# A change to a kernel

A Trainium2 kernel in raw Bass. Each change is traced through the code before it is run; then its result is given, and at the end why.

## The inputs

From the reference program:

~~~python
D_MODEL = 1024
BATCH = 1
SEQ = 512
DEPTH = 2
PLE_DIM = 256
A_HEADS = 8
A_HEAD_DIM = 64
IDX_HEADS = 4
IDX_DIM = 64
TOPK_MAX = 256
B_HEADS = 8
B_NOPE = 64
B_ROPE = 32
B_V = 64
Q_LORA = 384
KV_LORA = 256
C_CH = 512
CONV_W = 31
N_BRANCH = 3
BRANCH_W = 512
FF = (8 * D_MODEL + 3 * 256 - 1) // (3 * 256) * 256
ROPE_THETA = 10000.0
Q_BLOCK = 128
LN_EPS = 1e-5
RMS_EPS = 1e-6
ALPHA = (2 * DEPTH) ** 0.25
OUT_SCALE = (8 * DEPTH) ** -0.25
IN_SIZES = (A_HEADS * A_HEAD_DIM, A_HEAD_DIM, A_HEAD_DIM,
            IDX_HEADS * IDX_DIM, IDX_DIM, IDX_HEADS,
            Q_LORA, KV_LORA, B_ROPE,
            2 * C_CH,
            N_BRANCH * D_MODEL)
IN_SPLITS = tuple(int(v) for v in np.cumsum(IN_SIZES)[:-1])
N_IN = int(sum(IN_SIZES))
kernel_name = "hybrid_dsa_mla_conformer_deepnorm"
_drawn_inputs = setup_inputs
def setup_inputs(seed: int = 0) -> dict:
    key = jax.random.key(seed)
    ks = jax.random.split(key, 24)
    f32 = jnp.float32
    nrm = lambda k, shp, sc: jax.random.normal(k, shp, f32) * sc
    L, D = DEPTH, D_MODEL
    offset = jax.random.randint(ks[2], (BATCH, 1), 0, SEQ, dtype=jnp.int32)
    return {
        "x": nrm(ks[0], (BATCH, SEQ, D), 1.0),
        "p": nrm(ks[1], (DEPTH, BATCH, SEQ, PLE_DIM), 1.0),
        "positions": offset + jnp.arange(SEQ, dtype=jnp.int32)[None, :],
        "w_in": nrm(ks[3], (L, D, N_IN), D ** -0.5),
        "b_gate": nrm(ks[4], (L, N_BRANCH, D), 0.02),
        "q_norm_g": 1.0 + nrm(ks[5], (L, Q_LORA), 0.02),
        "w_uq": nrm(ks[6], (L, Q_LORA, B_HEADS * (B_NOPE + B_ROPE)), Q_LORA ** -0.5),
        "kv_norm_g": 1.0 + nrm(ks[7], (L, KV_LORA), 0.02),
        "w_ukv": nrm(ks[8], (L, KV_LORA, B_HEADS * (B_NOPE + B_V)), KV_LORA ** -0.5),
        "conv_w": nrm(ks[9], (L, CONV_W, C_CH), CONV_W ** -0.5),
        "conv_b": nrm(ks[10], (L, C_CH), 0.02),
        "conv_ln_g": 1.0 + nrm(ks[11], (L, C_CH), 0.02),
        "conv_ln_b": nrm(ks[12], (L, C_CH), 0.02),
        "w_branch": nrm(ks[13], (L, N_BRANCH, BRANCH_W, D), BRANCH_W ** -0.5 * OUT_SCALE),
        "w_out": nrm(ks[14], (L, D, D), D ** -0.5 * OUT_SCALE),
        "ln1_g": 1.0 + nrm(ks[15], (L, D), 0.02),
        "ln1_b": nrm(ks[16], (L, D), 0.02),
        "w_ffn_in": nrm(ks[17], (L, D, 2 * FF), D ** -0.5),
        "w_ffn_out": nrm(ks[18], (L, FF, D), FF ** -0.5 * OUT_SCALE),
        "w_ple_gate": nrm(ks[19], (L, D, D), D ** -0.5),
        "w_ple_proj": nrm(ks[20], (L, PLE_DIM, D), PLE_DIM ** -0.5 * OUT_SCALE),
        "ln2_g": 1.0 + nrm(ks[21], (L, D), 0.02),
        "ln2_b": nrm(ks[22], (L, D), 0.02),
    }
def setup_inputs(seed=0):
    import zlib
    import numpy as np
    out = dict(_drawn_inputs(seed))
    spreads = {}
    factors = {'b_gate': 8.0,
     'q_norm_g': 8.0,
     'w_uq': 3.286,
     'kv_norm_g': 8.0,
     'conv_b': 8.0,
     'conv_ln_g': 8.0,
     'conv_ln_b': 8.0}
    for name, (base, spread) in spreads.items():
        noise = np.random.default_rng([zlib.crc32(name.encode()), seed]).standard_normal(out[name].shape)
        drawn = base * np.exp(spread * noise) if base else spread * noise
        out[name] = __import__('jax').numpy.asarray(drawn.astype(out[name].dtype))
    for name, factor in factors.items():
        out[name] = (out[name] * factor).astype(out[name].dtype)
    return out
~~~

## The kernel

This version passes the check below. Parts that the changes do not touch are left out, as marked.

~~~python
from contextlib import ExitStack
import numpy as np
import concourse.bass as bass
from concourse import mybir
ALU = mybir.AluOpType
ACT = mybir.ActivationFunctionType
F32 = mybir.dt.float32
F32R = mybir.dt.float32r
I32 = mybir.dt.int32
P = 128
D = 1024
S = 512
L = 2
NT = S // P
DK = D // P
# ... lines 16 to 25 left out
FK = FF // P
# ... lines 27 to 37 left out
C_CKV = C_CQ + QL
C_KR = C_CKV + KVL
# ... lines 40 to 45 left out
TOKEN_GROUPS = [("idx", 452, 2, 4), ("cq", 416, 2, 4), ("ckv", 256, 4, 2), ("qa", 512, 2, 4)]
# ... lines 47 to 54 left out
T_BR = T_GATE + GATES
T_OUT = T_BR + 12
T_PP = T_OUT + DK
T_R = T_PP + 4
NR, NG = 2, DK // 2
NS = NG + FK - NR
T_S = T_R + 2 * NR
# ... lines 62 to 65 left out
TILE = 1024
LEAD = 3
WS = 4
# ... lines 69 to 98 left out
SELECT_LATE = SELECT[6 * SELECT_FRONT:]
# ... lines 100 to 169 left out
RING = 2 * WS
KH = DK // 2
FFN_UNITS = []
for _j in range(NS):
    FFN_UNITS += [("a11", _j), ("s3", _j)] + ([("s4", _j - 1)] if _j else [])
    FFN_UNITS += [("s2", _j), ("a12", _j), ("a22", _j), ("s1", _j)]
FFN_UNITS.append(("s4", NS - 1))
UNIT_AT = {u: i for i, u in enumerate(FFN_UNITS)}
NU = len(FFN_UNITS)
LOW_UNITS = [u for u in FFN_UNITS if u[0] not in ("a11", "a12", "a22")]
LOW_UNIT_AT = {u: i for i, u in enumerate(LOW_UNITS)}
NLOW = len(LOW_UNITS)
PRODUCT = {"a11": ("x", 0, 0), "a12": ("x", KH, 0), "s4": ("x", KH, HALF), "s1": ("t", 0, 0), "s3": ("t", 1, 0),
           "s2": ("t", 2, 0), "a22": ("t", 3, 0)}
A_BANK, E_BANK, B_BANK, G_BANK, S1_BANK, S2_BANK, S4_BANK = (0, 1), 2, 3, 4, 5, 6, 7
R_BANKS = ((2, 3), (1, 4))
T3, T2, T4, T1 = 1, 2, 3, 0
# ... lines 187 to 198 stand in the diff
        if kind not in ("a11", "a12", "a22"):
            dve.append((i - 4 + 0.5, ("low", i)))
    for j in range(NS):
        at = {kind: UNIT_AT[(kind, j)] for kind in PRODUCT}
        late = 1 if j < NG else 0
        act += [(at["a11"] + 1, ("m1", j)), (at["s3"] + 1, ("m7", j)), (at["s2"] + 1, ("u2", j)),
                (at["a12"] + 2 + late, ("th first", j)), (at["s4"] + 1, ("th second", j))]
        if j >= NG:
# ... lines 207 to 218 stand in the diff
def raw_count(t):
    if t < T_S + 4:
        return t // 2 + 1
    if t < T_FO:
        return T_S // 2 + (t - T_S) // 4 + 1
    return T_S // 2 + NS // 2 + (t - T_FO) // 2 + 1
# ... lines 225 to 246 left out
        self.engine, self.semaphore, self.base, self.n = engine, semaphore, 0, 0
# ... lines 248 to 252 left out
    def wait(self, back=0):
# ... lines 254 to 256 left out
def build(nc, x_t, ple_t, pos, freq, weights, params, out):
    with ExitStack() as ctx:
# ... lines 259 to 261 left out
        def sem(name):
            return ctx.enter_context(nc.semaphore(name))
        xh = sb("xh", 0, [P, DK, S], F32R)
        xl = sb("xl", 16384, [P, DK, S], F32R)
        wraw = sb("wraw", 32768, [P, 2, TILE])
        wh = sb("wh", 40960, [P, WS, TILE], F32R)
        wl = sb("wl", 57344, [P, WS, TILE], F32R)
# ... lines 269 to 354 left out
        psum = ctx.enter_context(nc.psum_tensor("banks", [P, 8, 512], F32))
        raw_loaded = [sem("raw_loaded0"), sem("raw_loaded1")]
        hi_ready, lo_ready, tile_used = sem("hi_ready"), sem("lo_ready"), sem("tile_used")
# ... lines 358 to 393 left out
            sem("z_ready"), sem("x_high"), sem("x_ready"), sem("z_full"))
        mean_copied, scale_copied, centered_out, scaled_out = (
            sem("mean_copied"), sem("scale_copied"), sem("centered_out"), sem("scaled_out"))
        p_high, p_low, pp_out, gated, h_done, ffn_th, ffn_s, ffn_high = (
            sem("p_high"), sem("p_low"), sem("pp_out"), sem("gated"), sem("h_done"), sem("ffn_th"), sem("ffn_s"),
# ... lines 399 to 404 stand in the diff
        sum1, sum3, sum2, sum4 = sem("sum1"), sem("sum3"), sem("sum2"), sem("sum4")
        m1_copied, m7_copied, u2_copied = sem("m1_copied"), sem("m7_copied"), sem("u2_copied")
        c11_ready, c21_ready, c22_ready = sem("c11_ready"), sem("c21_ready"), sem("c22_ready")
        th_first, th_second, product_first, product_second, high_first, high_second = (
            sem("th_first"), sem("th_second"), sem("product_first"), sem("product_second"), sem("high_first"),
# ... lines 410 to 422 left out
        def raw_tile(j, c):
            return wraw2[c][:] if j % 2 else wraw[:, c, :]
        def raw_unit(kind, j):
# ... lines 426 to 428 left out
                return raw_tile(j, 1)[:, 0:HT] if kind == "a11" else raw_tile(j, 1)[:, HT:TILE]
            if kind == "s3":
                return ring(wl_raw, UNIT_AT[("s3", j)])
            return psum[:, {"s1": S1_BANK, "s2": S2_BANK, "s4": S4_BANK}[kind], :]
# ... lines 433 to 439 left out
        def _(sp):
            for t in range(2):
                sp.dma_start(wraw[:, t, :], weights[t]).then_inc(raw_loaded[t], 16)
                for j in range(2 * t, DK if t else 2):
                    sp.dma_start(u[:, j], x_t[:, j]).then_inc(x_loaded[j], 16)
            sp.wait_ge(first_low, 1)
            def load(t, tile):
                sp.wait_ge(lo_ready, tile - 1)
                sp.dma_start(wraw[:, t, :], weights[bass.ds(tile, 1)].rearrange("a p n -> (a p) n")).then_inc(
# ... lines 449 to 454 stand in the diff
                first = layer * TILES
                with sp.Fori(first // 2 + (layer == 0), (first + T_S) // 2 + 1) as m:
                    for t in range(2):
                        load(t, m * 2 + t)
                for j in range(1, NS + 1):
                    for c in range(2):
                        load_block(j, c, layer, first + T_S + 2 * j + c)
                with sp.Fori((first + T_S) // 2 + NS + 1, (first + TILES) // 2) as m:
                    for t in range(2):
                        load(t, m * 2 + t)
            for k, j in enumerate(OUT_ORDER):
                sp.wait_ge(z_full, k + 1)
                sp.dma_start(out[:, j], u[:, j]).then_inc(out_stored, 16)
            sp.wait_ge(out_stored, 16 * DK)
        @block.gpsimd
        def _(pool):
# ... lines 471 to 481 left out
            def low(t, first):
                pool.wait_ge(hi_ready, first + (t + 1))
                nc.gpsimd.tensor_tensor(wl[:, t % WS, :], wraw[:, t % 2, :], wh[:, t % WS, :].bitcast(F32),
                                        ALU.subtract).then_inc(lo_ready, 1)
            pool.wait_ge(hi_ready, 1)
            nc.gpsimd.tensor_tensor(wl[:, 0, FIRST:TILE], wraw[:, 0, FIRST:TILE], wh[:, 0, FIRST:TILE].bitcast(F32),
                                    ALU.subtract).then_inc(lo_ready, 1)
            for k in range(1, WS):
                low(k, 0)
            def tiles(layer, a, b):
                with pool.Fori(layer * TILES // WS + a // WS, layer * TILES // WS + b // WS) as i:
                    for k in range(WS):
                        low(k, i * WS)
            def tap(layer, k):
                product, acc, h, w = yb[:, 2], yb[:, 3], hconv[:, 0, k:k + S], column("cw", k)
# ... lines 497 to 502 left out
                nc.gpsimd.tensor_scalar(product, h, w, None, ALU.mult).then_inc(product_ready, 1)
                pool.wait_ge(product_ready, at)
                nc.gpsimd.tensor_tensor(acc, acc, product, ALU.add).then_inc(tapped, 1)
            def add_blocks(total, block, layer, j, ready, base, done):
                pool.wait_ge(ready, base + (j + 1))
# ... lines 508 to 510 left out
            for layer in range(L):
                first = layer * TILES
                pool.sem_inc(passed, 1)
                tiles(layer, WS if layer == 0 else 0, T_GATE)
                for t in range(T_GATE, T_OUT):
# ... lines 516 to 518 left out
                    if t in V_LOW_AT:
                        n = V_LOW_AT[t]
                        pool.wait_ge(v_high, layer * BH + (n + 1))
                        nc.gpsimd.tensor_tensor(ukv_r[:, :, n * P + BN:n * P + P], ukv[:, :, n * P + BN:n * P + P],
                                                ukv_r[:, :, n * P:n * P + BN].bitcast(F32),
                                                ALU.subtract).then_inc(v_low, 1)
# ... lines 525 to 530 left out
                    if t == KA_LOW_AT:
                        pool.wait_ge(ka_high, layer + 1)
                        nc.gpsimd.tensor_tensor(ka_l[:], ka_t[:], ka_h[:].bitcast(F32),
                                                ALU.subtract).then_inc(ka_ready, 1)
                        pool.wait_ge(va_high, layer + 1)
                        nc.gpsimd.tensor_tensor(idx_r[:, :, G_VA:G_VA + AD], h_idx[:, :, G_VA:G_VA + AD],
                                                idx_r[:, :, G_VA - AD:G_VA].bitcast(F32),
                                                ALU.subtract).then_inc(va_low, 1)
# ... lines 539 to 541 left out
                    if t == T_BR + 1:
                        for c in range(4):
                            pool.wait_ge(y_high, layer * 12 + (c + 1))
                            nc.gpsimd.tensor_tensor(yl[1][:, c], yb[:, c], yh[1][:, c].bitcast(F32),
                                                    ALU.subtract).then_inc(yb_low, 1)
                    if t == T_BR + 3:
# ... lines 548 to 559 stand in the diff
            pool.wait_ge(u_ready, L * 16 + 2)
            pool.wait_ge(mean_copied, 1)
            for j in POOL_OUT:
                nc.gpsimd.tensor_tensor(u[:, j], u[:, j], sq[1][:, 0], ALU.subtract).then_inc(centered_out, 1)
            pool.wait_ge(scale_copied, 1)
# ... lines 565 to 571 left out
        for g, (name, ncol, nk, tiles) in enumerate(TOKEN_GROUPS):
            col[g] = sum(n for gg, (nm, n, _, _) in enumerate(TOKEN_GROUPS) if gg < g and nm == name)
            for k in range(tiles):
# ... lines 575 to 580 left out
        def _(act):
            act.dma_start(posi, pos).then_inc(tables_in, 16)
            act.dma_start(rope_tmp[:, 0, 0:48], freq).then_inc(tables_in, 16)
            for s in (ssq_ready, warmed):
                act.sem_inc(s, START)
# ... lines 586 to 588 left out
            def high(t, first):
                act.wait_ge(tile_used, first + (max(t - WS + 1, 0) + START))
                act.wait_ge(raw_loaded[t % 2], 16 * (first // TILES * RAWS + raw_count(t)))
                nc.scalar.activation(wh[:, t % WS, :], wraw[:, t % 2, :], ACT.Copy).then_inc(hi_ready, 1)
            def gate(t, first, bank, dst, bias, done):
                act.wait_ge(tile_used, first + (t + 1 + START))
                nc.scalar.activation(dst, psum[:, bank, :], ACT.Tanh, scale=0.5, bias=bias).then_inc(done, 1)
            def attention(layer, first):
                units, turns = layer * UNITS, layer * TURNS
                def arrived(kind, n, part=""):
                    act.wait_ge(turned, turns + (TURN_AT[(kind, n, part)] + 1))
# ... lines 600 to 699 left out
            def input_high(j):
                act.wait_ge(x_loaded[j], 16)
                nc.scalar.activation(xh[:, j], u[:, j], ACT.Copy).then_inc(x_high, 1)
            act.wait_ge(raw_loaded[0], 16)
            nc.scalar.activation(wh[:, 0, 0:FIRST], wraw[:, 0, 0:FIRST], ACT.Copy).then_inc(first_high, 1)
            input_high(0)
            nc.scalar.activation(wh[:, 0, FIRST:TILE], wraw[:, 0, FIRST:TILE], ACT.Copy).then_inc(hi_ready, 1)
# ... lines 707 to 714 left out
            for layer in range(L):
                first = layer * TILES
                for kind, n in FRONT:
                    if kind == "first half":
                        continue
                    if kind == "tile":
# ... lines 721 to 732 left out
                        if n in tile_group:
                            g, k = tile_group[n]
                            name, ncol, _, tiles = TOKEN_GROUPS[g]
# ... lines 736 to 810 left out
                act.wait_ge(tile_used, first + (T_OUT + START))
# ... lines 812 to 834 left out
                for j in range(DK):
                    norm_high(layer, 0, j)
                    if j % 2 == 0:
                        embedding_out(j // 2)
                        if j < 6:
                            high(T_PP + j // 2 + 1 + LEAD, first)
                def ffn(what, n):
                    at = layer * NS
                    used = layer * NU + 1
                    if what == "high":
                        kind, j = FFN_UNITS[n]
                        if n < RING:
                            act.wait_ge(tile_used, first + (T_R + n // 2 + 1 + START))
                        else:
                            act.wait_ge(unit_used, used + (n - RING))
                        if kind in ("a11", "a12", "a22"):
                            c = 0 if kind == "a12" else 1
                            if j % 2:
                                act.wait_ge(raw2_loaded[c], 16 * (layer * NS // 2 + (j + 1) // 2))
                            else:
                                act.wait_ge(raw_loaded[c], 16 * (layer * RAWS + raw_count(T_S + 2 * j + c)))
                        else:
                            act.wait_ge({"s1": sum1, "s2": sum2, "s3": sum3, "s4": sum4}[kind], at + (j + 1))
                        nc.scalar.activation(ring(wh, n), raw_unit(kind, j), ACT.Copy).then_inc(unit_high, 1)
                    elif what == "tile":
                        act.wait_ge(unit_used, used + (NU - RING + 2 * n + 1))
                        if n == 0:
                            act.sem_inc(hi_ready, 2 * NS)
                        high_tile(T_FO + n)
                    elif what == "t high":
                        act.wait_ge(t_made, layer * T_MADE[T1] + T_MADE[n])
                        nc.scalar.activation(t_hi[:, n], t_raw[:, n], ACT.Copy,
                                             scale=-1.0 if n in (T2, T4) else 1.0).then_inc(t_high, 1)
                    elif what == "bias":
                        act.wait_ge(x_ready, layer * 16 + (DK + n + 1))
                        act.wait_ge(t_made, layer * T_MADE[T1] + T_MADE[T1])
                        nc.scalar.activation(u[:, n], u[:, n], ACT.Identity, bias=column("l1b", n)).then_inc(x_raw, 1)
                    elif what == "gate":
                        gate(T_R + 2 * n, first, R_BANKS[n][0], th[:, n, :], 0.0, ffn_th)
                    elif what == "hidden high":
                        act.wait_ge(ffn_s, layer * NR + (n + 1))
                        nc.scalar.activation(hh[:, n, :], th[:, n, :], ACT.Copy, scale=0.5).then_inc(ffn_high, 1)
                    elif what == "m1":
                        act.wait_ge(unit_used, used + UNIT_AT[("a11", n)])
# ... lines 879 to 886 left out
                    elif what == "u2":
                        act.wait_ge(unit_used, used + UNIT_AT[("s2", n)])
# ... lines 889 to 896 left out
                    elif what == "th second" and n < NG:
                        act.wait_ge(c22_ready, at + (n + 1))
                        act.wait_ge(unit_used, used + UNIT_AT[("s4", n)])
# ... lines 900 to 903 left out
                        if n == NG:
                            act.wait_ge(h_done, layer * FK + NR)
                        nc.scalar.activation(th_half[0], psum[:, G_BANK, 0:HALF], ACT.Tanh,
                                             scale=0.5).then_inc(th_first, 1)
                    elif what == "high first":
# ... lines 909 to 914 stand in the diff
                        act.wait_ge(unit_used, used + UNIT_AT[("s4", n)])
                        nc.scalar.activation(th_half[1], psum[:, A_BANK[n % 2], 0:HALF], ACT.Tanh,
                                             scale=0.5).then_inc(th_second, 1)
                    elif what == "high second":
                        act.wait_ge(product_second, at + (n + 1))
                        nc.scalar.activation(hh[:, n - NG + NR, HALF:S], psum[:, A_BANK[n % 2], 0:HALF], ACT.Copy,
                                             scale=-0.5).then_inc(high_second, 1)
                def high_tile(t):
                    act.wait_ge(raw_loaded[t % 2], 16 * (layer * RAWS + raw_count(t)))
                    nc.scalar.activation(wh[:, t % WS, :], wraw[:, t % 2, :], ACT.Copy).then_inc(hi_ready, 1)
                high(T_R + LEAD, first)
                for _, (what, n) in FFN_ACT:
                    ffn(what, n)
                for k in range(PARTS * DK):
                    if k == 0:
                        ffn("tile", LEAD)
                    elif T_FO + k + LEAD < TILES or layer < L - 1:
                        high(T_FO + k + LEAD, first)
# ... lines 933 to 955 left out
        def _(pe):
            def three(out, wh_, wl_, xh_, xl_, start, stop, onto=False):
                nc.tensor.matmul(out, wh_, xh_, start=start, stop=False, skip_group_check=onto)
                nc.tensor.matmul(out, wh_, xl_, start=False, stop=False, skip_group_check=onto)
# ... lines 960 to 968 stand in the diff
                for c, bank in enumerate(outs):
                    for k in ks:
                        if ready is not None and c == 0:
                            ready(k)
                        last = three(psum[:, bank, :], h[:, k, c * P:c * P + P], lw[:, k, c * P:c * P + P],
                                     src_h[:, k], src_l[:, k], k == 0, k == nk - 1)
                if ks[-1] == nk - 1:
                    last.then_inc(tile_used, 1)
            def group(t, layer, first):
                g, part = tile_group[t]
                name, ncol, nk, tiles = TOKEN_GROUPS[g]
# ... lines 980 to 991 left out
                src_h, src_l, k0 = (xh, xl, 0) if g < 4 else (ch, cl, 0 if name == "uq" else 3)
# ... lines 993 to 1036 left out
            def attention(layer, first):
# ... lines 1038 to 1082 left out
                def value(hd):
# ... lines 1084 to 1092 left out
                    high, low = pt_h[hd % 2], pt_l
# ... lines 1094 to 1179 left out
            pe.sem_inc(tile_used, START)
# ... lines 1181 to 1183 left out
            pe.sem_inc(passed, 1)
            for layer in range(L):
# ... lines 1186 to 1202 left out
                pe.sem_inc(passed, 1)
# ... lines 1204 to 1226 left out
                def side_by_side(t, bank, src_h, src_l, ready):
                    for c in range(2):
                        arrived(t + c, first)
                    for kk in range(DK):
                        ready(kk)
                        cols = slice(kk * P, kk * P + P)
                        for c in range(2):
                            last = three(psum[:, bank + c, :], wh[:, (t + c) % WS, cols], wl[:, (t + c) % WS, cols],
                                         src_h[:, kk], src_l[:, kk], kk == 0, kk == DK - 1)
                            if kk == DK - 1:
                                last.then_inc(tile_used, 1)
                for k in range(DK):
                    if k < 2:
                        if k == 0:
                            pe.wait_ge(u_ready, layer * 16 + 2)
                            side_by_side(T_OUT, 2, mh, ml, merged_block)
                        continue
                    pe.wait_ge(u_ready, layer * 16 + (k + 1))
                    project(T_OUT + k, first, mh, ml, DK, [2 + k % 2])
# ... lines 1246 to 1249 left out
                    for c in range(2):
                        embedding(q, c, layer, first)
                def x_block(kk):
                    pe.wait_ge(x_ready, layer * 16 + (DK + kk + 1))
# ... lines 1254 to 1260 stand in the diff
                    source, k0, token = PRODUCT[kind]
                    if kind in ("a12", "a22"):
                        arrived(T_S + 2 * j + (kind == "a22"), first)
                    elif kind == "a11":
# ... lines 1265 to 1269 left out
                    if kind == "a11" and j == 1:
                        pe.wait_ge(ffn_s, layer * NR + NR)
                    elif kind == "a11" and j >= NG + 2:
                        pe.wait_ge(h_done, layer * FK + (NR + j - 2 - NG + 1))
                    elif kind == "a11" and j >= 2:
# ... lines 1275 to 1306 left out
                pe.sem_inc(tile_used, 2 * NS)
                for j in range(DK):
                    pe.wait_ge(u_ready, layer * 16 + (DK + j + 1))
                    if j < 2:
                        pe.wait_ge((c21_ready, c11_ready)[j], layer * NS + NS)
# ... lines 1312 to 1320 left out
        def _(dve):
# ... lines 1322 to 1338 left out
            dve.sem_inc(u_ready, 2)
            dve.wait_ge(first_high, 1)
            v.tensor_tensor(wl[:, 0, 0:FIRST], wraw[:, 0, 0:FIRST], wh[:, 0, 0:FIRST].bitcast(F32),
                            ALU.subtract).then_inc(first_low, 1)
            for j in range(DK):
                dve.wait_ge(x_high, j + 1)
                v.tensor_tensor(xl[:, j], u[:, j], xh[:, j].bitcast(F32), ALU.subtract).then_inc(x_ready, 1)
# ... lines 1346 to 1380 left out
            def select(step, back):
# ... lines 1382 to 1386 left out
                dve.sem_inc(passed, 1)
# ... lines 1388 to 1395 left out
            def attention(layer, last_conv_input):
                units, turns = layer * UNITS, layer * TURNS
                acc = psum[:, 5, :]
                def mask(n):
# ... lines 1400 to 1408 left out
                    dve.sem_inc(passed, 1)
# ... lines 1410 to 1416 left out
                def turned_lows(n):
# ... lines 1418 to 1422 left out
                    v.tensor_tensor(turned_blocks(pt_l, n), src, turned_blocks(pt_h[n // NT % 2], n).bitcast(F32),
                                    ALU.subtract).then_inc(prob_low, 1)
# ... lines 1425 to 1448 left out
                def lows(kind, which):
# ... lines 1450 to 1461 left out
                    if mixer == "A":
                        v.tensor_tensor(q_h[AD:P, n % 2, :], psum[0:AD, bank, :], q_h[0:AD, n % 2, :].bitcast(F32),
                                        ALU.subtract)
                        v.tensor_tensor(q_l[0:AD, n % 2, :], psum[AD:P, bank, :], q_l[AD:P, n % 2, :].bitcast(F32),
                                        ALU.subtract).then_inc(qk_low, 1)
                        return
                    rows, hi, lo = (BQ, q_h, q_l) if part == "q" else (BN, k_h, k_l)
                    v.tensor_tensor(lo[0:rows, n % 2, :], psum[0:rows, bank, :], hi[0:rows, n % 2, :].bitcast(F32),
                                    ALU.subtract).then_inc(qk_low, 1)
                    if part == "k" and n == 0:
                        dve.wait_ge(v_high, layer * BH + 1)
                        v.tensor_tensor(ukv_r[:, :, BN:P], ukv[:, :, BN:P], ukv_r[:, :, 0:BN].bitcast(F32),
                                        ALU.subtract).then_inc(v_first, 1)
# ... lines 1475 to 1481 left out
                for slot in range(UNITS + NORM_LAG):
# ... lines 1483 to 1488 left out
                    late = SELECT_LATE[k:k + 2] if k >= 0 else []
# ... lines 1490 to 1506 left out
            def norm(layer, n, start, tile):
# ... lines 1508 to 1568 left out
                v.tensor_tensor(var4, by_square[:, 0:NT], scale4, ALU.subtract).then_inc(var_ready, 1)
# ... lines 1570 to 1584 left out
                for j in range(DK + 1):
# ... lines 1586 to 1595 left out
                    if 0 <= i < DK and not last:
                        dve.wait_ge(x_high, x0 + (DK + i + 1))
                        v.scalar_tensor_tensor(xl[:, i], u[:, i], column(b, i), xh[:, i].bitcast(F32), ALU.add,
                                               ALU.subtract).then_inc(x_ready, 1)
            dve.sem_inc(passed, 1)
            for layer in range(L):
# ... lines 1602 to 1634 left out
                def c_lows(n):
                    dve.wait_ge(scratch_act, layer * SCRATCH + (n + 1))
                    v.scalar_tensor_tensor(cl[:, n - 4], psum[:, n % 4, :], column("gq", n - 4),
                                           ch[:, n - 4].bitcast(F32), ALU.mult, ALU.subtract).then_inc(c_low, 1)
# ... lines 1639 to 1680 left out
                dve.sem_inc(passed, 1)
# ... lines 1682 to 1688 left out
                for c in range(4):
                    dve.wait_ge(y_high, layer * 12 + (5 + c))
                    v.tensor_tensor(yl[0][:, c], ya[:, c], yh[0][:, c].bitcast(F32), ALU.subtract).then_inc(y_low, 1)
                def branch(q):
# ... lines 1693 to 1709 left out
                    if br == 2:
                        for c in range(2):
                            n = 2 * pair + c
                            dve.wait_ge(merged_high, layer * DK + (n + 1))
                            v.scalar_tensor_tensor(ml[:, n], gb[:, n], 0.5, mh[:, n].bitcast(F32), ALU.mult,
                                                   ALU.subtract).then_inc(merged_low, 1)
# ... lines 1716 to 1720 left out
                def swish(j):
# ... lines 1722 to 1725 left out
                    if j >= 1:
                        dve.wait_ge(y_high, layer * 12 + (8 + j))
                        v.scalar_tensor_tensor(yl[2][:, j - 1], conv(j - 1), 0.5,
                                               yh[2][:, j - 1].bitcast(F32), ALU.mult, ALU.subtract).then_inc(y_low, 1)
# ... lines 1730 to 1743 left out
                v.tensor_tensor(pl[:], praw[:], ph[:].bitcast(F32), ALU.subtract).then_inc(p_low, 1)
                steps.stage(layer * V_LAYER + VS_LN1)
                def residual(j):
                    if j < DK:
                        dve.wait_ge(scaled, layer * DK + (j + 1))
                        v.scalar_tensor_tensor(u[:, j], xl[:, j].bitcast(F32), ALPHA, psum[:, 4 + j % 4, :], ALU.mult,
                                               ALU.add).then_inc(residual_ready, 1)
                norm(layer, 0, residual, lambda j: T_OUT + j)
# ... lines 1752 to 1754 left out
                made = layer * T_MADE[T1]
                dve.wait_ge(z_ready, layer * 16 + DK)
                dve.wait_ge(pp_out, layer * DK + DK)
                def ffn(what, n):
                    at = layer * NS
                    used = layer * NU + 1
                    if what == "low":
                        kind, j = FFN_UNITS[n]
# ... lines 1763 to 1768 stand in the diff
                                                   u[:, k, last_half], ALU.add, ALU.subtract).then_inc(t_made, 1)
                    elif what == "t" and n == T2:
                        dve.wait_ge(t_made, made + T_MADE[T3])
                        for k in range(KH):
                            v.scalar_tensor_tensor(t_raw[:, T2, k], u[:, k, first_half], column("l1b", k),
                                                   t_raw[:, T3, k], ALU.add, ALU.add).then_inc(t_made, 1)
                    elif what == "t" and n == T4:
                        dve.wait_ge(t_made, made + T_MADE[T2])
                        for k in range(KH):
                            v.scalar_tensor_tensor(t_raw[:, T4, k], u[:, KH + k, first_half], column("l1b", KH + k),
                                                   t_raw[:, T2, k], ALU.add, ALU.subtract).then_inc(t_made, 1)
                    elif what == "t" and n == T1:
                        v.tensor_tensor(t_raw[:, T1], u[:, 0:KH, first_half], u[:, 0:KH, last_half],
                                        ALU.subtract).then_inc(t_made, 1)
                    elif what == "t low":
                        dve.wait_ge(t_high, layer * 4 + (T_ORDER.index(n) + 1))
                        if n in (T1, T3):
                            ins = v.tensor_tensor(t_lo[:, n], t_raw[:, n], t_hi[:, n].bitcast(F32), ALU.subtract)
# ... lines 1787 to 1790 left out
                    elif what == "hidden":
# ... lines 1792 to 1795 left out
                        dve.wait_ge(tile_used, first + (T_R + 2 * n + 2 + START))
                        v.tensor_tensor(tc, tc, psum[:, R_BANKS[n][1], :], ALU.mult).then_inc(ffn_s, 1)
                    elif what == "hidden low":
                        dve.wait_ge(ffn_high, layer * NR + (n + 1))
                        v.scalar_tensor_tensor(hl[:, n, :], th[:, n, :], 0.5, hh[:, n, :].bitcast(F32), ALU.mult,
                                               ALU.subtract).then_inc(h_done, 1)
                    elif what == "sum3":
                        i, j = UNIT_AT[("s3", n)], n
                        for c in range(2):
                            if j % 2:
                                dve.wait_ge(raw2_loaded[c], 16 * (layer * NS // 2 + (j + 1) // 2))
                            else:
                                dve.wait_ge(raw_loaded[c], 16 * (layer * RAWS + raw_count(T_S + 2 * j + c)))
                        if i < RING:
                            dve.wait_ge(tile_used, first + (T_R + i // 2 + 1 + START))
                        else:
                            dve.wait_ge(unit_used, used + (i - RING))
                        v.tensor_tensor(raw_unit("s3", j), raw_unit("a11", j), raw_unit("a21", j),
                                        ALU.add).then_inc(sum3, 1)
                    elif what == "sum1":
                        if n >= 1:
                            dve.wait_ge(unit_low, layer * NLOW + (LOW_UNIT_AT[("s1", n - 1)] + 1))
                        v.tensor_tensor(raw_unit("s1", n), raw_unit("a22", n), raw_unit("a21", n),
                                        ALU.add).then_inc(sum1, 1)
                    elif what == "sum2":
                        dve.wait_ge(sum1, at + (n + 1))
                        if n >= 1:
                            dve.wait_ge(unit_low, layer * NLOW + (LOW_UNIT_AT[("s2", n - 1)] + 1))
                            dve.wait_ge(sum4, at + n)
                        v.tensor_tensor(raw_unit("s2", n), raw_unit("s1", n), raw_unit("a11", n),
                                        ALU.add).then_inc(sum2, 1)
                    elif what == "sum4":
                        dve.wait_ge(sum2, at + (n + 1))
                        if n >= 1:
                            dve.wait_ge(unit_low, layer * NLOW + (LOW_UNIT_AT[("s4", n - 1)] + 1))
                        v.tensor_tensor(raw_unit("s4", n), raw_unit("s2", n), raw_unit("a12", n),
                                        ALU.add).then_inc(sum4, 1)
# ... lines 1833 to 1840 left out
                    elif what == "c21":
                        dve.wait_ge(unit_used, used + UNIT_AT[("a22", n)])
                        dve.wait_ge(u2_copied, at + (n + 1))
                        if n < NG:
                            v.scalar_tensor_tensor(psum[:, G_BANK, HALF:S], psum[:, E_BANK, 0:HALF], -1.0, u2[:],
                                                   ALU.mult, ALU.subtract).then_inc(c21_ready, 1)
# ... lines 1847 to 1851 left out
                    elif what == "c22":
                        dve.wait_ge(unit_used, used + UNIT_AT[("s1", n)])
                        dve.wait_ge(m7_copied, at + (n + 1))
                        if n < NG:
                            v.scalar_tensor_tensor(psum[:, A_BANK[n % 2], HALF:S], psum[:, A_BANK[n % 2], 0:HALF], -1.0,
                                                   m7[:], ALU.mult, ALU.subtract).then_inc(c22_ready, 1)
# ... lines 1858 to 1867 left out
                    elif what in ("low first", "low second") and n < NG:
                        c = int(what == "low second")
# ... lines 1870 to 1878 left out
                    elif what in ("product first", "product second"):
                        c = int(what == "product second")
                        g = psum[:, A_BANK[n % 2] if c else G_BANK, 0:HALF]
                        dve.wait_ge((th_first, th_second)[c], at + (n + 1))
                        steps.done(v.scalar_tensor_tensor(g, th_half[c], 1.0, g, ALU.add, ALU.mult))
                        steps.wait()
                        dve.wait_ge((c21_ready, c22_ready)[c], at + (n + 1))
                        v.tensor_tensor(g, g, up_half[c], ALU.mult).then_inc((product_first, product_second)[c], 1)
                    elif what == "low first":
# ... lines 1888 to 1893 stand in the diff
                    elif what == "low second":
                        dve.wait_ge(high_second, layer * (NS - NG) + (n - NG + 1))
                        k = n - NG + NR
                        v.scalar_tensor_tensor(hl[:, k, HALF:S], psum[:, A_BANK[n % 2], 0:HALF], -0.5,
                                               hh[:, k, HALF:S].bitcast(F32), ALU.mult, ALU.subtract).then_inc(h_done, 1)
                for _, (what, n) in FFN_DVE:
# ... lines 1900 to 1904 left out
def padded(tiles):
    return np.concatenate([tiles, np.zeros(tiles.shape[:2] + (TILE - tiles.shape[2],), tiles.dtype)], axis=2)
def token_tiles(w, ncol, nk):
    k = w.shape[0] // P
    rows = np.zeros((k // nk, P, nk, TILE // nk), w.dtype)
    rows[:, :, :, 0:ncol] = w.reshape(k // nk, nk, P, ncol).transpose(0, 2, 1, 3)
    return rows.reshape(k // nk, P, TILE)
# ... lines 1912 to 1914 left out
def weight_tiles(w_in, w_uq, w_ukv, w_branch, w_out, w_ffn_in, w_ffn_out, w_ple_gate, w_ple_proj):
# ... lines 1916 to 1919 left out
    tiles = [token_tiles(idx, 452, 2), token_tiles(cq, 416, 2), token_tiles(cols(C_CKV, C_KR), 256, 4),
# ... lines 1921 to 1941 left out
        (a11, a12), (a21, a22) = [np.split(block, 2, axis=2) for block in pair]
# ... lines 1943 to 1948 left out
    return np.concatenate(tiles, axis=0)
_OUT = (P, DK, S)
def kernel(x, p, positions, w_in, b_gate, q_norm_g, w_uq, kv_norm_g, w_ukv, conv_w, conv_b, conv_ln_g, conv_ln_b,
# ... lines 1952 to 1960 left out
    tiles = np.concatenate([weight_tiles(*[w[i] for w in ws]) for i in range(L)], axis=0)
# ... lines 1962 to 1979 left out
    args = [nc.dram_tensor(n, a.shape, mybir.dt.from_np(a.dtype), kind="ExternalInput").ap()
            for n, a in arrays.items()]
    args.append(nc.dram_tensor("out", _OUT, F32, kind="ExternalOutput").ap())
# ... lines 1983 to 1986 left out
~~~

## The check

Each version is built for the chip and then run in the instruction-level simulator with its race detector on. The run must end, and the outputs must be finite and agree with the reference within bounds. A version can fail by a data race, a semaphore race, a deadlock, NaN or inf, wrong values, a read of memory that it has not written, or a refusal by the build. The simulator fills memory that was never written with NaN and refuses most reads of bytes that still belong to an earlier tile. The race detector takes semaphore waits and drains, with what follows from them, as order. Queue order serves between TensorE's matmuls and transposes, except in the row-tile case below; on another engine it does not order a compute instruction's write after an earlier compute instruction's read, whatever the distance. It also counts as data races, when nothing orders them, two engines on one PSUM bank and 32-partition quadrant, reads included; two matmuls from different row tiles of one tiling mode into one bank and quadrant; and two Pool instructions in which different Q7 cores both read or both write the same 16 partitions, the cores being counted from each operand's start partition. A wait on an engine's compute instruction covers its earlier compute instructions. Most reads of SBUF or PSUM bytes last written under another tensor's name are refused, padding included.

## Change 1, to the kernel above

~~~diff
--- before.py
+++ after.py
@@ -187,12 +187,13 @@
 T_MADE = {T3: 4, T2: 8, T4: 12, T1: 13}
 T_ORDER = (T3, T2, T4, T1)
 def ffn_steps():
-    act = [(-9, ("t high", T3)), (-8.9, ("gate", 0)), (-8.8, ("t high", T2)), (-4.4, ("gate", 1)), (-1.4, ("t high", T4)),
+    act = [(-9, ("t high", T3)), (-8.9, ("t high", T2)), (-8.8, ("gate", 0)), (-4.4, ("gate", 1)), (-1.4, ("t high", T4)),
            (1.2, ("t high", T1)), (10, ("hidden high", 0)), (17, ("hidden high", 1))]
     act += [(1.6 + 0.6 * j, ("bias", j)) for j in range(DK)]
-    dve = [(-9, ("t", T3)), (-8.9, ("t", T2)), (-8.8, ("t low", T3)), (-8.7, ("t low", T2)), (-8.6, ("hidden", 0)),
-           (-6, ("sum3", 0)), (-4.6, ("sum1", 0)), (-2.4, ("t", T4)), (-0.3, ("t", T1)), (-0.2, ("t low", T4)),
-           (-0.1, ("t low", T1)), (1.55, ("hidden", 1)), (11, ("hidden low", 0)), (18, ("hidden low", 1))]
+    dve = [(-9.1, ("tile low", T_R + 2)), (-9, ("t", T3)), (-8.95, ("t", T2)), (-8.9, ("tile low", T_R + 3)), (-8.8, ("t low", T3)),
+           (-8.7, ("t low", T2)), (-8.6, ("hidden", 0)), (-6, ("sum3", 0)), (-4.6, ("sum1", 0)), (-3.9, ("sum4", 0)),
+           (-1.4, ("t", T4)), (-0.3, ("t", T1)), (-0.2, ("t low", T4)), (-0.1, ("t low", T1)), (1.55, ("hidden", 1)),
+           (11, ("hidden low", 0)), (18, ("hidden low", 1))]
     pool = []
     for i, (kind, j) in enumerate(FFN_UNITS):
         act.append((i - (6 if kind in ("a12", "a22") else 5) + 0.5, ("high", i)))
@@ -207,12 +208,14 @@
             act += [(at["a22"] + 3, ("high first", j)), (at["s4"] + 3, ("high second", j))]
         dve += [(at["a12"] + 1, ("c11", j)), (at["a22"] + 1, ("c21", j)), (at["s1"] + 1, ("c22", j)),
                 (at["a22"] + 2 + late, ("product first", j)), (at["a22"] + 4, ("low first", j)),
-                (at["s4"] + 2, ("product second", j)), (at["s4"] + 4, ("low second", j)),
-                (at["s2"] - 6, ("sum2", j)), (at["a11"] - 1 + 0.6, ("sum4", j))]
+                (at["s4"] + 2, ("product second", j)), (at["s4"] + (3 if late else 4), ("low second", j)),
+                (at["s2"] - 6, ("sum2", j))]
+        if j:
+            dve.append((at["a11"] - 1 + 0.6, ("sum4", j)))
         pool += [(at[kind] - 5, ("low", at[kind])) for kind in ("a11", "a12", "a22")]
         if j < NS - 1:
             at = UNIT_AT[("a11", j + 1)]
-            dve += [(at - 6 if j else 0.2, ("sum3", j + 1)), (at - 4.4, ("sum1", j + 1))]
+            dve += [(at - 6 if j else 1.56, ("sum3", j + 1)), (at - 4.4, ("sum1", j + 1))]
     act += [(NU - 6 + 0.6, ("tile", 0)), (NU - 4 + 0.6, ("tile", 1)), (NU - 2 + 0.6, ("tile", 2))]
     return [sorted(steps, key=lambda step: step[0]) for steps in (act, dve, pool)]
 FFN_ACT, FFN_DVE, FFN_POOL = ffn_steps()
@@ -399,6 +402,7 @@
             sem("ffn_high"))
         raw2_loaded = [sem("raw2_loaded0"), sem("raw2_loaded1")]
         x_raw = sem("x_raw")
+        r_low = sem("r_low")
         t_made, t_high, t_low = sem("t_made"), sem("t_high"), sem("t_low")
         unit_high, unit_low, unit_used = sem("unit_high"), sem("unit_low"), sem("unit_used")
         a11_low = sem("a11_low")
@@ -449,6 +453,8 @@
                     raw_loaded[t], 16)
             def load_block(j, c, layer, tile):
                 sp.wait_ge(lo_ready, tile - 3)
+                if j >= 2:
+                    sp.wait_ge(sum4, layer * NS + (j - 1))
                 loaded = (raw_loaded, raw2_loaded)[j % 2][c]
                 sp.dma_start(raw_tile(j, c), weights[bass.ds(tile, 1)].rearrange("a p n -> (a p) n")).then_inc(loaded, 16)
             for layer in range(L):
@@ -548,12 +554,14 @@
                         for j in range(1, CK):
                             add_blocks(csq_sum, lambda j: csq[:, j], layer, j, squared_c, layer * CK, csq_added)
                 pool.sem_inc(passed, 1)
-                tiles(layer, T_OUT, T_S)
+                tiles(layer, T_OUT, T_R)
+                for t in range(T_R, T_S - 2):
+                    low(t, first)
+                pool.wait_ge(r_low, layer * 2 + 2)
+                pool.sem_inc(lo_ready, 2)
                 for _, (what, n) in FFN_POOL:
                     kind, j = FFN_UNITS[n]
                     pool.wait_ge(unit_high, layer * NU + (n + 1))
-                    if kind != "a11":
-                        pool.wait_ge(sum4, layer * NS + (j + 1))
                     nc.gpsimd.tensor_tensor(ring(wl, n), raw_unit(kind, j), ring(wh, n).bitcast(F32),
                                             ALU.subtract).then_inc(a11_low if kind == "a11" else lo_ready, 1)
                 tiles(layer, T_FO, TILES)
@@ -909,6 +917,7 @@
                         act.wait_ge(product_first, at + (n + 1))
                         if n == NS - 2:
                             act.wait_ge(lo_ready, first + (T_S + 2 * NS - 1))
+                            act.wait_ge(sum4, layer * NS + NS)
                         nc.scalar.activation(hh[:, n - NG + NR, 0:HALF], psum[:, G_BANK, 0:HALF], ACT.Copy,
                                              scale=-0.5).then_inc(high_first, 1)
                     elif what == "th second":
@@ -960,9 +969,10 @@
                 return nc.tensor.matmul(out, wl_, xh_, start=False, stop=stop, skip_group_check=onto)
             def arrived(t, first):
                 pe.wait_ge(lo_ready, first + (t + 1))
-            def project(t, first, src_h, src_l, nk, outs, ready=None, ks=None):
+            def project(t, first, src_h, src_l, nk, outs, ready=None, ks=None, waits=True):
                 ks = range(nk) if ks is None else ks
-                arrived(t, first)
+                if waits:
+                    arrived(t, first)
                 n = len(outs) * P
                 h = wh[:, t % WS, 0:nk * n].rearrange("p (k n) -> p k n", k=nk)
                 lw = wl[:, t % WS, 0:nk * n].rearrange("p (k n) -> p k n", k=nk)
@@ -1254,7 +1264,8 @@
                 side_by_side(T_R, R_BANKS[0][0], xh, xl, x_block)
                 pe.wait_ge(pp_out, layer * DK + DK)
                 for c in range(2):
-                    project(T_R + 2 + c, first, xh, xl, DK, [R_BANKS[1][c]])
+                    pe.wait_ge(r_low, layer * 2 + (c + 1))
+                    project(T_R + 2 + c, first, xh, xl, DK, [R_BANKS[1][c]], waits=False)
                 def unit(i):
                     kind, j = FFN_UNITS[i]
                     at = layer * NS + j
@@ -1763,6 +1774,10 @@
                         dve.wait_ge(unit_high, layer * NU + (n + 1))
                         v.tensor_tensor(ring(wl, n), raw_unit(kind, j), ring(wh, n).bitcast(F32),
                                         ALU.subtract).then_inc(unit_low, 1)
+                    elif what == "tile low":
+                        dve.wait_ge(hi_ready, first + (n + 1))
+                        v.tensor_tensor(wl[:, n % WS, :], wraw[:, n % 2, :], wh[:, n % WS, :].bitcast(F32),
+                                        ALU.subtract).then_inc(r_low, 1)
                     elif what == "t" and n == T3:
                         for k in range(KH):
                             v.scalar_tensor_tensor(t_raw[:, T3, k], u[:, KH + k, last_half], bias_step[:, k:k + 1],
@@ -1888,6 +1903,7 @@
                         dve.wait_ge(high_first, layer * (NS - NG) + (n - NG + 1))
                         if n == NS - 2:
                             dve.wait_ge(lo_ready, first + (T_S + 2 * NS))
+                            dve.wait_ge(sum4, layer * NS + NS)
                         k = n - NG + NR
                         steps.done(v.scalar_tensor_tensor(hl[:, k, 0:HALF], psum[:, G_BANK, 0:HALF], -0.5,
                                                           hh[:, k, 0:HALF].bitcast(F32), ALU.mult, ALU.subtract))
~~~

### Trace

1. Hunks in order.
   - Schedule: ACT puts `t high T2` before `gate 0`. DVE gains `tile low` T_R+2 and T_R+3, moves `sum4 0` to -3.9, T4 to -1.4 and `sum3 1` to 1.56. `low second` of j < NG moves from s4+4 to s4+3.
   - New semaphore `r_low`.
   - SP `load_block`: an added `sum4` wait for j >= 2.
   - Pool: `tiles` ends at T_R, then two `low`s, a wait on `r_low`, `sem_inc(lo_ready, 2)`; the `sum4` wait of unit lows is removed.
   - ACT `high first` and DVE `low first` at n == NS-2: an added `sum4` wait.
   - PE `project`: `waits=False` for T_R+2 and T_R+3, with `r_low` waits.
   - DVE: the `tile low` body.

2. Numbers. FF = 8959//768*256 = 2816, so FK = 22, NG = 4, NR = 2, NS = 24. T_S = T_R+4 and T_R = T_OUT+12. The old `tiles(layer, T_OUT, T_S)` used WS = 4 strides, so T_R is also a multiple of 4. `range(T_R, T_S - 2)` gives exactly T_R and T_R+1.

3. `tile low` on T_R+2: it reads `wraw[:, 0]` and `wh` slot 2, and writes `wl` slot 2. `hi_ready >= first+T_R+3` is the increment of exactly this tile's `high`. That `high` waited `tile_used >= first+T_R-1+START`, so PE had finished tile T_R-2, the earlier tenant of slot 2. PE had also waited for Pool's write there, so the write after write is ordered. T_R+3 is the same with slot 3. All operands are full-partition SBUF, legal on DVE.

4. Could `sem_inc(lo_ready, 2)` fire while `low(T_R+1)` is in flight and satisfy PE's `arrived(T_R+1)`? Pool first waits for `r_low` 2. That needs `hi_ready` for T_R+3, which needs `raw_loaded[1]` for T_R+3, whose SP load waited `lo_ready >= first+T_R+2`. At that time only the real `low(T_R+1)` can supply that value. The chain closes the question.

5. Loads after it. T_S waits `lo_ready >= first+T_S-1`, reached only through the `sem_inc` after both DVE lows. T_S+1 waits first+T_S. Both raw slots are free then. Block 1 (raw2) waits first+T_S-1 and first+T_S, so no earlier than before. PE reading T_R+2 waits `r_low >= 2*layer+1` and T_R+3 waits +2; both increments are DVE's, in its FIFO order.

6. The removed Pool wait. It made `lo_ready` imply that DVE had read the raw tiles for the sums.
   - Block j overwrites block j-2. `sum4 >= layer*NS + (j-1)` is block j-2's own sum4. For j=2 it is 1 (block 0), for j=13 it is 12 (block 11), for j=24 it is 23 (block 22).
   - sum4(n) waits sum2(n), and sum2(n) waits sum1(n). sum3 lies earlier on DVE, so the wait covers all four reads.
   - `lo_ready >= tile-3` for c=0 is T_S+2(j-2)+1, the a12 low; for c=1 it is one more, the a22 low. `a11` is earlier on Pool. Pool's `unit_high` waits cover the ACT reads.
   - Block 1 of layer 1 overwrites block 23 of layer 0 without a sum4 wait. Its `lo_ready` value follows layer 1's `r_low`, a later DVE instruction, which covers sum4(23).

7. Do the raw-load semaphores stay unambiguous? The next increment of the same semaphore comes only after sum4(j-2) and the low of j-2, both downstream of DVE's and ACT's waits on the earlier load. They do.

8. Other users of the implied ordering: the n == NS-2 waits. `high first` waits lo T_S+47, the a12 of block 23, and formerly got sum4(23) through Pool; `sum4, layer*NS + NS` replaces it. `low first` gets the same explicit wait; queue order is not relied on there. Uses in omitted lines cannot be checked.

9. Deadlock at that wait. a11(22) = 153, a22(22) = 158, a11(23) = 160. ACT `high first` 22 is at 161, and DVE `sum4 23` at 159.6. The latter needs low of s4(22), unit 162, at 158.5, which needs ACT `high 162` at 157.5. It also needs sum2(23) at 157 and sum1(23) at 155.6. DVE reaches `product first` 22 at 160, after sum4(23). Pool's a12(23), unit 164, needs ACT at 158.5. No cycle.

10. Deadlock at the start. ACT `high(T_R+3)` precedes the FFN list. `t high T2` needs t_made 8, from DVE's -8.95 entry, which does not need gate 0. DVE `tile low T_R+3` needs only that `high`. `hidden 0` needs gate 0 at -8.8 on ACT. Then sum3(0) needs loads T_S and T_S+1, released by Pool after `r_low` 2, already issued. ACT's gate 1 needs PE on T_R+2, which needs `r_low` and pp_out. All move forward.

11. Early `sum4 0`: it comes after sum1 (-4.6) and sum2 (-4), reads bank 6 and a raw SBUF tile, and writes bank 7. R phase uses banks 2, 3, 1, 4 and units begin in 0, 1, so bank 7 has no printed owner then. DVE had waited `pp_out` DK before the list. A single PSUM input keeps the instruction legal; the Trainium skill's PSUM page says a second one would read as zeros.

12. T4 at -1.4 on DVE: what precedes it is low 2 at -1.5, needing `high 2` at ACT -2.5. ACT `t high T4` at -1.4 comes after that. T1 follows at -0.3, before the bias entries at 1.6 overwrite `u`. T_ORDER counts 1..4 still match the ACT order T3, T2, T4, T1.

13. sum3(1) at 1.56: low of s1(0) is at 1.5, sum1(1) at 1.6, ACT's high of unit 7 at 2.5. Its `tile_used` wait is T_R+4, which `hidden 1` at 1.55 already meets. sum4(1) at 5.6 follows low of s4(0) at 4.5. sum2(1) at 3 finds sum4 at 1.

14. `low second` of j < NG at s4+3 still follows `product second` at s4+2. It ties with c11(j+1), and the stable sort puts it first. Its body is omitted, but an earlier read of its A bank only frees that bank sooner; no ACT `high second` step exists for j < NG. Whether `t_hi[T2]` shares bytes with anything read before gate 0 lies in omitted allocations; T3's piece was already written there at that time.

15. Weighing: no printed line gives a fault. The riskiest new access is the SP load over block j-2 while DVE may still sum from it, closed by `sp.wait_ge(sum4, layer * NS + (j - 1))`. Next is the hand-over of `lo_ready`, closed by the T_R+3 load's own wait. The forecast is a pass, with the omitted aliases as the remaining doubt.

Verdict before the run: it passes the check (chance of passing: 84 in 100).

### Result

The version failed with a data race.

~~~text
PsumBankConflict: PSUM bank conflict (core 0): Activation READ(banks) and the earlier DVE READ(banks) both use PSUM bank 6, partitions 0-31, and nothing orders them: the earlier instruction is DVE instruction #764 and engine Activation is only synchronized with DVE instructions through #763.
Prior Instruction I-19373 : DVE TensorTensor wait:S[sum2]>=1 out=[dt.float32@banks_set+3584:[[4096, 128], [1, 512]]] in=[dt.float32@banks_set+3072:[[4096, 128], [1, 512]], dt.float32@sb_wraw_51_set+512:[[2048, 128], [1, 512]]] op=AluOpType.add  update:S[sum4]++1
Current Instruction I-2525 : ACT Activation wait:S[sum2]>=1 out=[dt.float32r@sb_wh_52_set+1024:[[4096, 128], [1, 512]]] in=[dt.float32@banks_set+3072:[[4096, 128], [1, 512]], 0, 1, 0] func=ActivationFunctionType.Copy  update:S[unit_high]++1
~~~

## Trying a fix

The message says that DVE #764 (`wait:S[sum2]>=1`, `update:S[sum4]++1`), which is `sum4` 0, and ACT's `high` of unit 2, `s2` 0 (`update:S[unit_high]++1`), both read bank 6, `S2_BANK`. ACT waits only for `sum2`, so it is ordered through #763. Before the change `sum4` 0 stood at -0.4, after DVE's `low` 2 at -1.5, whose `unit_high` wait put it behind ACT's read at -2.5. The entry `(-3.9, ("sum4", 0))` removes that order. Step 11 looked only at bank 7. The repair must put ACT's read after the early `sum4`, so unit `s2` 0 waits for `sum4` too. Moving `sum4` 0 back would undo the early sum. For n >= 1, `low` of `s2` n at a11-0.5 still precedes `sum4` n at a11-0.4; a wait there would deadlock.

~~~diff
--- before.py
+++ after.py
@@ -864,4 +864,6 @@
                         else:
                             act.wait_ge({"s1": sum1, "s2": sum2, "s3": sum3, "s4": sum4}[kind], at + (j + 1))
+                            if kind == "s2" and j == 0:
+                                act.wait_ge(sum4, at + 1)
                         nc.scalar.activation(ring(wh, n), raw_unit(kind, j), ACT.Copy).then_inc(unit_high, 1)
                     elif what == "tile":
~~~

ACT's bank 6 read in each layer now follows `sum4` 0, at count `layer * NS + 1`. No cycle arises: DVE reaches -3.9 without `unit_high` of unit 2, and its first `low`, unit 1, comes at -2.5. The `sum1` and `sum2` reads of the same banks keep their old order. The remaining risk is a fault behind this one, in the moved `low second`, whose body is left out, or in left-out aliases of the moved T steps. Chance of passing: 82 in 100.

The patched version passed the check.

The pass confirms that the added wait closes the conflict in both layers; the patched version was not run on a chip. The sentence above about the `sum1` and `sum2` reads of the same banks is wrong. `sum1` reads only raw tiles and writes bank 5, and `sum2` reads bank 5 and writes bank 6. ACT's `high` steps of `s2` 0 and then `s1` 0 come after both, through the wait on `sum2`, as before. It cures the fault, and the early `sum4` 0 stays. What it gives up is the overlap of ACT's copy of unit `s2` 0 with that sum. The other place to mend is `ffn_steps`, with `sum4` 0 put just after `low` 2 at -1.5, which gives back part of the early move.

## Why change 1 failed

The rule that decides is that two engines on one PSUM bank and quadrant need an order even when both only read. It stands in the check's text and in the Trainium skill's PSUM page. Before the change, a wait of DVE's own `low` step on `unit_high` protected these lines. A chip would be harmed if the reads overlap: that page gives `PSUM_COLLISION` and mostly wrong data for ScalarE-read against VectorE-read. This kernel on a chip is not run.

The trace in hindsight. Step 11 went wrong. It noted that the early `sum4` "reads bank 6", then asked only who owned bank 7, the bank written, and how many PSUM inputs the instruction had. It left out other engines' reads of bank 6.

Step 12 held the missing numbers: low 2 at -1.5, needing `high 2` at ACT -2.5. Set beside -3.9, they show that the DVE wait now comes too late to separate the reads.

Step 15 therefore named the wrong riskiest access, and its "no printed line gives a fault" was false. The unit positions in steps 9, 13 and 14 recount correctly. In the patched version the new `sum4` wait supplies the order that step 11 should have asked for.

To carry over. When a step that reads or writes a PSUM bank is moved in one engine's schedule, list the other engines' reads and writes of that bank in the same quadrants. Check that each is still ordered against the moved step, by the wait that did it before or by another.
